# A change to a kernel

A Trainium2 kernel in raw Bass. Each change is traced through the code before it is run; then its result is given, and at the end why.

## The inputs

From the reference program:

~~~python
D_MODEL = 1024
BATCH = 1
SEQ = 512
DEPTH = 2
DEC_BATCH = 8
DEC_SEQ = 1
PAST_LEN = 512
PAGE_SIZE = 128
DEPTH_A = DEPTH // 2
DEPTH_B = DEPTH - DEPTH_A
A_HEAD = 64
A_HEADS = D_MODEL // A_HEAD
LORA_DECAY = 64
LORA_AAA = 64
LORA_MV = 32
LORA_GATE = 160
LNX_EPS = 64e-5
WINDOWS = (128, 512, 2048)
DILATIONS = (1, 4, 16)
N_GROUPS_B = len(WINDOWS)
B_HEAD = 64
B_HEADS_PER_GROUP = D_MODEL // B_HEAD
B_KV_HEADS = 4
B_REP = B_HEADS_PER_GROUP // B_KV_HEADS
QBLOCK = 128
N_BUCKETS = 32
MAX_DISTANCE = 2048
MOE_GROUPS = 4
MOE_EXPERTS_PER_GROUP = 4
MOE_EXPERTS = MOE_GROUPS * MOE_EXPERTS_PER_GROUP
MOE_TOP_K = 2
MOE_HIDDEN = 512
ALPHA = (2.0 * DEPTH) ** 0.25
BETA = (8.0 * DEPTH) ** -0.25
LN_EPS = 1e-5
kernel_name = 'yoco_rwkv7_dilated_hmoe_step'
~~~

The reference program's inputs, by name, type and shape:

~~~text
x_prompt: float32 [1, 512, 1024]
x_sample: float32 [8, 1, 1024]
state_a_wkv: float32 [1, 8, 16, 64, 64]
state_a_shift: float32 [1, 8, 1024]
cache_kv_g0: float32 [8, 128, 2, 4, 64]
cache_kv_g1: float32 [8, 512, 2, 4, 64]
cache_kv_g2: float32 [8, 512, 2, 4, 64]
ln_g: float32 [2, 2, 1024]
ln_b: float32 [2, 2, 1024]
a_mu: float32 [1, 6, 1024]
a_w_rkv: float32 [1, 3, 1024, 1024]
a_w0: float32 [1, 1024]
a_w1: float32 [1, 1024, 64]
a_w2: float32 [1, 64, 1024]
a_a0: float32 [1, 1024]
a_a1: float32 [1, 1024, 64]
a_a2: float32 [1, 64, 1024]
a_v0: float32 [0, 1024]
a_v1: float32 [0, 1024, 32]
a_v2: float32 [0, 32, 1024]
a_g1: float32 [1, 1024, 160]
a_g2: float32 [1, 160, 1024]
a_k_k: float32 [1, 1024]
a_k_a: float32 [1, 1024]
a_r_k: float32 [1, 16, 64]
a_lnx_g: float32 [1, 1024]
a_lnx_b: float32 [1, 1024]
a_w_o: float32 [1, 1024, 1024]
b_w_kv: float32 [1024, 3, 2, 4, 64]
b_w_q: float32 [1, 1024, 3072]
b_w_o: float32 [1, 1024, 1024]
rel_bias: float32 [32, 48]
moe_w_gc: float32 [2, 1024, 4]
moe_b_gc: float32 [2, 4]
moe_w_gf: float32 [2, 1024, 4, 4]
moe_b_gf: float32 [2, 4, 4]
moe_w_gate: float32 [2, 16, 1024, 512]
moe_w_up: float32 [2, 16, 1024, 512]
moe_w_down: float32 [2, 16, 512, 1024]
~~~

## The kernel

This version passes the check below. Parts that the changes do not touch are left out, as marked.

~~~python
import math
from contextlib import ExitStack
import numpy as np
import concourse.bass as bass
from concourse import mybir
F32 = mybir.dt.float32
I32 = mybir.dt.int32
U32 = mybir.dt.uint32
ACT = mybir.ActivationFunctionType
ALU = mybir.AluOpType
AX = mybir.AxisListType.X
D = 1024
# ... lines 13 to 16 left out
KT = D // 128
# ... lines 18 to 36 left out
CAP = 96
SUBS = CAP // 32
# ... lines 39 to 86 left out
def constants():
# ... lines 88 to 90 left out
    c.add("ident", np.eye(128, dtype=np.float32))
# ... lines 92 to 119 left out
class Core:
# ... lines 121 to 157 left out
    def c(self, name, rows=128):
        at, n = self.layout.at[name]
        return self.const[0:rows, at:at + n]
# ... lines 161 to 177 left out
    def take_chunk(self, pe):
        i = self.used
        pe.wait_ge(self.landed[self.slot_of[i]], self.lands_at[i])
        self.used += 1
        return self.slots[self.slot_of[i]]
# ... lines 183 to 188 left out
        self.core, self.chunks = core, chunks
    def upto(self, sp, used_here, stop, pool=range(RING)):
        core = self.core
# ... lines 192 to 194 left out
def to_feature_major(core, rows, feats, feed=None, wait=None):
    nc, ps = core.nc, core.banks
    turned, copied = core.sem("turned"), core.sem("turn_copied")
    core.used_at_block = core.used
    with nc.Block() as block:
# ... lines 200 to 204 left out
        def _(pe):
            for b in range(2 * TILES):
# ... lines 207 to 210 left out
                for q in range(4):
                    kt = 4 * half + q
                    ins = pe.transpose(ps[b % 8][:, q * 128:q * 128 + n], rows[0:n, tile, kt * 128:(kt + 1) * 128],
                                       core.c("ident")[0:n, 0:n])
# ... lines 215 to 223 left out
def time_mix_projections(core, vecs, out, kk, feed, low_dram):
    nc, ps, io = core.nc, core.banks, core.io
    with ExitStack() as own:
# ... lines 227 to 243 left out
        S = core.sem
# ... lines 245 to 255 left out
        core.used_at_block = core.used
        with nc.Block() as block:
# ... lines 258 to 293 left out
            def _(pe):
                ident = core.c("ident")
                pe.wait_ge(ident_in, 16)
                for t in range(TILES):
# ... lines 298 to 302 left out
                    for kt in range(KT):
                        bank = ps[2 * (t % 4) + kt // 4]
                        ins = pe.transpose(bank[:, (kt % 4) * 128:(kt % 4) * 128 + n], xrows[t][:, kt * 128:(kt + 1) * 128], ident[0:n, 0:n])
# ... lines 306 to 308 left out
                pe.transpose(ps[2][:, 0:104], vrows, ident[0:104, 0:104]).then_inc(vec_turned, 1)
                pe.wait_ge(shift_in, 16)
                pe.wait_ge(kept_hi, 2)
                for kt in range(KT):
                    ins = pe.transpose(ps[3][:, kt * 8:kt * 8 + 8], shrows[:, kt * 128:(kt + 1) * 128], ident[0:REQ, 0:REQ])
# ... lines 314 to 333 left out
                w = as_k(256)(core.take_chunk(pe))
# ... lines 335 to 343 left out
                for c in range(1, 4):
                    w = as_k(256)(core.take_chunk(pe))
# ... lines 346 to 370 left out
                for mt in range(KT):
                    job = WAK + 3 * mt
                    if mt % 2 == 0:
                        w = as_k(256)(core.take_chunk(pe))
# ... lines 375 to 387 left out
                for mt in range(KT):
                    if mt % 2 == 0:
                        w = as_k(256)(core.take_chunk(pe))
# ... lines 391 to 470 left out
            def _(act):
# ... lines 472 to 501 left out
                evacuate(GATE, low_ga, ACT.Sigmoid)
                evacuate(GATE + 1, low_gb, ACT.Sigmoid, rows=slice(0, 32))
# ... lines 504 to 506 left out
                for mt in range(KT):
                    job = WAK + 3 * mt
                    evacuate(job, out["w"][:, mt], ACT.Sigmoid, bias=vecs[:, 48 + mt:49 + mt])
                    evacuate(job + 1, out["a"][:, mt], ACT.Sigmoid, bias=vecs[:, 56 + mt:57 + mt])
# ... lines 511 to 526 left out
def time_mix_chunks(core, f, kk):
    nc, ps, io = core.nc, core.banks, core.io
    QUADS = PAIRS // 2
    with ExitStack() as own:
# ... lines 531 to 566 left out
        S = core.sem
# ... lines 568 to 580 left out
        ident = core.c("ident")
# ... lines 582 to 592 left out
        with nc.Block() as block:
# ... lines 594 to 616 left out
            def _(pe):
                def warm(n):
                    for i in range(n):
                        pe.matmul(ps[i % 2][:, :], ident, core.const[:, 0:512], start=True, stop=True)
# ... lines 621 to 635 left out
                def turn_t(k, l):
# ... lines 637 to 644 left out
                    for q in range(QUADS):
                        ins = pe.transpose(ps[2][:, 128 * q:128 * q + 128], Tt[k % 2][:, q], ident)
# ... lines 647 to 676 left out
                def turn_v_b(c):
                    pe.wait_ge(ks_copied, 2 * c + 2)
                    for q in range(QUADS):
                        ins = pe.transpose(ps[3][:, 128 * q:128 * q + 128], VS[c % 2][:, 2 * q:2 * q + 2], ident)
                    ins.then_inc(v_ready, 1)
                    for q in range(QUADS):
                        ins = pe.transpose(ps[4][:, 128 * q:128 * q + 128], B[c % 2][:, 2 * q:2 * q + 2], ident)
                    ins.then_inc(bt_ready, 1)
                def turn_k(c):
                    pe.wait_ge(v_copied, c + 1)
                    for q in range(QUADS):
                        ins = pe.transpose(ps[3][:, 128 * q:128 * q + 128], K[c % 2][:, 2 * q:2 * q + 2], ident)
                    ins.then_inc(kt_ready, 1)
                def turn_vector(n):
                    if n:
                        pe.wait_ge(vec_copied, 2 * n)
                    for kt in range(KT):
                        ins = pe.transpose(ps[5 + kt // 4][0:REQ, (kt % 4) * 128:(kt % 4 + 1) * 128], names[n][1][:, kt, SEQ:ROWS], ident)
# ... lines 695 to 713 left out
                def turn_w(c):
# ... lines 715 to 717 left out
                    for q in range(QUADS):
                        ins = pe.transpose(ps[7][:, 128 * q:128 * q + 128], WT[:, 2 * q:2 * q + 2], ident)
# ... lines 720 to 1000 left out
        with nc.Block() as block:
            @block.tensor
            def _(pe):
                for p in range(PAIRS):
                    ins = pe.transpose(ps[p // 4][0:64, (p % 4) * 128:(p % 4) * 128 + 128], M[:, p], core.c("ident"))
                ins.then_inc(done, 1)
                pe.wait_ge(back, 16)
                for kt in range(KT):
                    ins = pe.transpose(ps[2][:, kt * 8:kt * 8 + 8], yrows[:, kt * 128:(kt + 1) * 128], ident[0:REQ, 0:REQ])
# ... lines 1010 to 1026 left out
    nc, ps, io = core.nc, core.banks, core.io
# ... lines 1028 to 1032 left out
        S = core.sem
# ... lines 1034 to 1039 left out
        core.used_at_block = core.used
# ... lines 1041 to 1161 left out
def output_rows(core, z, rows, feed, stop):
    nc, ps = core.nc, core.banks
    mm, ev = core.sem("out_product"), core.sem("out_added")
    req, req_added = core.sem("request_product"), core.sem("request_added")
    core.used_at_block = core.used
    with nc.Block() as block:
# ... lines 1168 to 1171 left out
        def _(pe):
            job = 0
            for q in range(4):
                w = as_k(256)(core.take_chunk(pe))
# ... lines 1176 to 1201 left out
def norm_rows(core, rows, layer, which, stores, combine=None, final_rows=None, then=None):
# ... lines 1203 to 1216 left out
        core.used_at_block = core.used
# ... lines 1218 to 1309 left out
def gate_up(slot, i, q):
    return slot.rearrange("p (m k n) -> p m k n", m=2, k=2)[:, :, i, 128 * q:128 * q + 128]
def expert_layer(core, rows, x, layer, plan, feed, stop):
    nc, ps, io = core.nc, core.banks, core.io
    with ExitStack() as own:
        extra = core.sb(own, "ring_extra", [128, EXTRA, SLOT])
        core.slots = core.slots[0:RING] + [extra[:, i] for i in range(EXTRA)]
# ... lines 1317 to 1328 left out
        xT = core.sb(own, "xT", [128, KT, CAP])
        sg = core.sb(own, "sg", [128, SUBS, 128])
        hid = core.sb(own, "hid", [128, SUBS, 128])
        hT = core.sb(own, "hT", [128, SUBS, 128])
        lgT = xT[:, :, :].rearrange("p k t -> p (k t)")
        over = hid[:, :, :].rearrange("p u k -> p (u k)")[:, 0:112].rearrange("p (e k) -> p e k", e=16)
        ge = hT[:, :, :].rearrange("p u k -> p (u k)")[:, 0:16 * SPILLS].rearrange("p (w e) -> p w e", e=16)
        yo = [core.sb(own, f"yo{i}", [128, SUBS, 256]) for i in range(2)]
# ... lines 1337 to 1342 left out
        gu, sd, gd, hd = core.sem("gate_up"), core.sem("sigmoid"), core.sem("gated"), core.sem("hidden")
        ht, hc = core.sem("hidden_turned"), core.sem("hidden_copied")
        yd, yc, ys = core.sem("down"), core.sem("down_copied"), [core.sem(f"down_stored{i}") for i in range(2)]
        v = {n: core.sem("spill_" + n) for n in ("x_turned", "x_copied", "gate_up", "sigmoid", "gated", "hidden",
                                                 "turned", "h_copied", "down", "y_copied", "stored", "slot_free", "x_landed", "passed")}
        v_landed = [core.sem(f"spill_weights_landed{j}") for j in range(2)]
        core.used_at_block = core.used
        steps = {}
        turned_in = (2, 7)
# ... lines 1352 to 1354 left out
        with nc.Block() as block:
            @block.vector
            def _(dve):
# ... lines 1358 to 1362 left out
                    dve.wait_ge(d, count["n"])
                def by_tile(a):
                    return a.rearrange("p (o e) -> p o e", o=1).to_broadcast([128, TILES, a.shape[1]])
                step(dve.memset(L[:, 4, :], 0.0))
                step(dve.memset(at[:, 0, :], 0.0))
                for b in range(0, 2 * TILES, 2):
                    tile, n = b // 2, tile_rows(b // 2)
                    dve.wait_ge(turned, b + 1)
                    src = ps[b % 8][:, :].rearrange("p (q t) -> p q t", q=4)[:, :, 0:n]
                    dve.tensor_copy(x[:, 0:4, tile * 128:tile * 128 + n], src).then_inc(copied, 1)
                dve.wait_ge(lg, 1)
                dve.tensor_copy(lgT[:, 0:HALF], ps[0][:, 0:HALF]).then_inc(lgc, 1)
                dve.wait_ge(lt, 1)
                step(dve.tensor_reduce(L[:, 0:4, :], ps[2][:, :].rearrange("p (t g c) -> p t c g", t=4, g=4)[:, :, 0:20, :], AX, ALU.add))
                dve.wait_ge(lt, 2)
                step(dve.tensor_reduce(L[0:REQ, 4, :], ps[3][0:REQ, 0:128].rearrange("p (g c) -> p c g", g=4)[:, 0:20, :], AX, ALU.add))
                dve.wait_ge(core.router_landed, 16 * 8)
                step(dve.tensor_tensor(L[:, :, :], L[:, :, :], by_tile(br), ALU.add))
                Lg = L[:, :, 0:4]
                rank4 = by_tile(core.c("rank16")[:, 0:4])
                rank16 = by_tile(core.c("rank16"))
                step(dve.tensor_reduce(s[:, :, 0:1], Lg, AX, ALU.max))
                step(dve.tensor_tensor(g[:, :, :, 1], Lg, s[:, :, 0:1].to_broadcast([128, TILES, 4]), ALU.subtract), "group_logits")
                step(dve.scalar_tensor_tensor(g[:, :, :, 0], g[:, :, :, 1], 0.0, rank4, ALU.is_ge, ALU.mult))
                step(dve.tensor_reduce(s[:, :, 1:2], g[:, :, :, 0], AX, ALU.max))
                step(dve.tensor_tensor(g[:, :, :, 0], g[:, :, :, 0], s[:, :, 1:2].to_broadcast([128, TILES, 4]), ALU.is_lt))
                other = g[:, :, :, 0:1].to_broadcast([128, TILES, 4, 4])
                step(dve.scalar_tensor_tensor(le[:, 0].rearrange("p t (g e) -> p t g e", g=4), other, NEG,
                                              L[:, :, 4:20].rearrange("p t (g e) -> p t g e", g=4), ALU.mult, ALU.add))
                for k in range(2):
                    m = s[:, :, 2 + k:3 + k]
                    step(dve.tensor_reduce(m, le[:, 0], AX, ALU.max))
                    step(dve.tensor_tensor(o[:, k], le[:, 0], m.to_broadcast([128, TILES, 16]), ALU.is_equal))
                    step(dve.tensor_tensor(o[:, k], o[:, k], rank16, ALU.mult))
                    step(dve.tensor_reduce(s[:, :, 4:5], o[:, k], AX, ALU.max))
                    step(dve.tensor_tensor(o[:, k], o[:, k], s[:, :, 4:5].to_broadcast([128, TILES, 16]), ALU.is_equal))
                    if k == 0:
                        step(dve.scalar_tensor_tensor(le[:, 0], o[:, 0], 3.0 * NEG, le[:, 0], ALU.mult, ALU.add))
                step(dve.tensor_tensor(s[:, :, 5:6], s[:, :, 3:4], s[:, :, 2:3], ALU.subtract), "pair_logit")
                for k in range(2):
                    step(dve.tensor_tensor(o[:, k], o[:, k], core.c("valid").rearrange("p (t o) -> p t o", o=1).to_broadcast([128, TILES, 16]), ALU.mult))
                step(dve.tensor_tensor(o[:, 2], o[:, 0], o[:, 1], ALU.add), "selected")
                dve.wait_ge(ex, 2)
                step(dve.tensor_reduce(s[:, :, 6:7], g[:, :, :, 2], AX, ALU.add))
                step(dve.scalar_tensor_tensor(s[:, :, 6:7], s[:, :, 7:8], 1.0, s[:, :, 6:7], ALU.add, ALU.mult))
                step(dve.reciprocal(plan["weights"][:, 0, :].rearrange("p (t o) -> p t o", o=1), s[:, :, 6:7]))
                step(dve.tensor_tensor(plan["weights"][:, 1, :].rearrange("p (t o) -> p t o", o=1),
                                       plan["weights"][:, 0, :].rearrange("p (t o) -> p t o", o=1), s[:, :, 7:8], ALU.mult))
                dve.wait_ge(rk, 2)
                total = ps[5][:, 0:80].rearrange("p (t e) -> p t e", t=TILES)
                for t in range(TILES - 1):
                    step(dve.tensor_tensor(at[:, t + 1, :], total[:, t, :], at[:, t, :], ALU.add))
                step(dve.tensor_tensor(cnt[:, 0], total[:, 4, :], at[:, 4, :], ALU.add))
                step(dve.tensor_tensor(le[:, 0], ps[4][:, 0:80].rearrange("p (t e) -> p t e", t=TILES), at[:, :, :], ALU.add))
                step(dve.tensor_tensor(le[:, 0], le[:, 0], by_tile(core.c("place")), ALU.add))
                step(dve.tensor_tensor(over[:, :, :], cnt[:, 0].rearrange("p (e o) -> p e o", o=1).to_broadcast([128, 16, 7]),
                                       core.c("steps").rearrange("p (o k) -> p o k", o=1).to_broadcast([128, 16, 7]), ALU.is_gt))
                step(dve.tensor_reduce(cnt[:, 1], over[:, :, :], AX, ALU.add))
                step(dve.tensor_tensor_scan(cnt[:, 2], core.c("ones")[:, 0:16], cnt[:, 1], 0.0, ALU.mult, ALU.add))
                step(dve.tensor_tensor(cnt[:, 3], cnt[:, 2], cnt[:, 1], ALU.subtract))
                step(dve.scalar_tensor_tensor(cnt[:, 3], cnt[:, 3], float(SPILL), core.c("spilled"), ALU.mult, ALU.add))
                step(dve.tensor_tensor(le[:, 1], le[:, 0], by_tile(core.c("full")), ALU.is_ge))
                step(dve.tensor_tensor(le[:, 1], le[:, 1], by_tile(cnt[:, 3]), ALU.mult))
                step(dve.tensor_tensor(le[:, 0], le[:, 0], le[:, 1], ALU.add))
                for k in range(2):
                    step(dve.tensor_tensor(le[:, 1], le[:, 0], o[:, k], ALU.mult))
                    step(dve.tensor_reduce(sf[:, k], le[:, 1], AX, ALU.add))
                    step(dve.tensor_copy(plan["slots"][:, k, :], sf[:, k, :]), f"slots{k}")
                step(dve.tensor_tensor(ge[:, :, :], core.c("spillno").rearrange("p (w e) -> p w e", e=16),
                                       cnt[:, 2:3, :].to_broadcast([128, SPILLS, 16]), ALU.is_ge))
                step(dve.tensor_reduce(ef[:, :], ge[:, :, :], AX, ALU.add))
                step(dve.tensor_scalar(ef[:, :], ef[:, :], 15.0, None, ALU.min))
                step(dve.tensor_copy(plan["expert"][:, :], ef[:, :]))
                step(dve.tensor_copy(plan["spills"][:, :], cnt[:, 2, 15:16]), "plan")
                def take(e):
                    if e:
                        dve.wait_ge(gu, SUBS * e)
                    for h in range(2):
                        dve.wait_ge(xt, 2 * e + h + 1)
                        dve.tensor_copy(xT[:, 4 * h:4 * h + 4, :], ps[5 + h][:, :].rearrange("p (q t) -> p q t", q=4)[:, :, 0:CAP]).then_inc(xc, 1)
# ... lines 1443 to 1456 stand in the diff
                        dve.wait_ge(v["x_turned"], i + 2)
                        for h in range(2):
                            ins = dve.tensor_copy(xT[:, 4 * h:4 * h + 4, 0:SPILL], ps[5 + h][:, :].rearrange("p (q t) -> p q t", q=4)[:, :, 0:SPILL])
                            ins.then_inc(v["x_copied"], 1)
                        for u in range(2):
                            dve.wait_ge(v["sigmoid"], 2 * i + u + 1)
                            dve.tensor_tensor(sg[:, u], sg[:, u], ps[u][:, 0:128], ALU.mult).then_inc(v["gated"], 1)
                            dve.wait_ge(v["gated"], 2 * i + u + 1)
                            dve.tensor_tensor(hid[:, u], sg[:, u], ps[u][:, 128:256], ALU.mult).then_inc(v["hidden"], 1)
                        for u in range(2):
                            dve.wait_ge(v["turned"], 2 * i + u + 1)
                            dve.tensor_copy(hT[:, u], ps[turned_in[u]][:, 0:128]).then_inc(v["h_copied"], 1)
                take(0)
                for e in range(EXPERTS):
                    gated(e, 0)
                    gated(e, 1)
# ... lines 1473 to 1480 stand in the diff
                gate = io["moe_w_gate"][layer].rearrange("e (k p) n -> e p k n", p=128)
                up = io["moe_w_up"][layer].rearrange("e (k p) n -> e p k n", p=128)
                down = io["moe_w_down"][layer].rearrange("e (k p) n -> e p k n", p=128)
                half = lambda slot, m: slot[:, 1024 * m:1024 * m + 1024].rearrange("p (k n) -> p k n", k=2)
                sp.wait_ge(d, steps["plan"])
                n = spills(sp)
                with sp.Fori(0, SPILLS) as i:
                    with sp.If(i < n):
                        e = sp.value_load(plan["expert"][0:1, bass.ds(i, 1)], min_val=0, max_val=EXPERTS - 1)
                        pick = lambda w: w[bass.ds(e, 1)].rearrange("o p k n -> (o p) k n")
                        for j in range(4):
                            sp.wait_ge(v["slot_free"], 6 * i + j + 1)
                            sp.dma_start(half(v_ring[j % 2], 0), pick(gate)[:, 2 * j:2 * j + 2]).then_inc(v_landed[j % 2], 16)
                            sp.dma_start(half(v_ring[j % 2], 1), pick(up)[:, 2 * j:2 * j + 2]).then_inc(v_landed[j % 2], 16)
                            if j == 0:
                                sp.wait_ge(scat, 16 * 2 * TILES)
                                sp.wait_ge(v["x_turned"], i + 1)
                                sp.dma_start(v_x[:, :], core.expert_in[bass.ds(SPILL_AT + SPILL * i, 128), :]).then_inc(v["x_landed"], 16)
                        for j in range(2):
                            sp.wait_ge(v["slot_free"], 6 * i + 4 + j + 1)
                            sp.dma_start(v_ring[j].rearrange("p (k n) -> p k n", k=2), pick(down)[:, 2 * j:2 * j + 2]).then_inc(v_landed[j], 16)
                feed.upto(sp, 6 * EXPERTS, stop, every)
            @block.scalar
            def _(act):
                for b in range(1, 2 * TILES, 2):
                    tile, n = b // 2, tile_rows(b // 2)
                    act.wait_ge(turned, b + 1)
                    src = ps[b % 8][:, :].rearrange("p (q t) -> p q t", q=4)[:, :, 0:n]
                    act.activation(x[:, 4:8, tile * 128:tile * 128 + n], src, ACT.Copy).then_inc(copied, 1)
                act.wait_ge(lg, 2)
                act.activation(lgT[:, HALF:ROWS], ps[1][:, 0:HALF], ACT.Copy).then_inc(lgc, 1)
                act.wait_ge(d, steps["group_logits"])
                act.activation(g[:, :, :, 2], g[:, :, :, 1], ACT.Exp).then_inc(ex, 1)
                act.wait_ge(d, steps["pair_logit"])
                act.activation(s[:, :, 7:8], s[:, :, 5:6], ACT.Exp).then_inc(ex, 1)
                act.sem_inc(v["y_copied"], 2)
                act.sem_inc(v["stored"], 64)
                act.wait_ge(d, steps["plan"])
                n = spills(act)
                with act.Fori(0, SPILLS) as i:
                    with act.If(i < n):
                        for u in range(2):
                            act.wait_ge(v["gate_up"], 2 * i + u + 1)
                            act.activation(sg[:, u], ps[u][:, 0:128], ACT.Sigmoid).then_inc(v["sigmoid"], 1)
                        act.wait_ge(v["stored"], 64 * i + 64)
                        for u in range(2):
                            act.wait_ge(v["down"], 2 * i + u + 1)
                            act.activation(v_y[:, u], ps[3 + u][:, 0:256], ACT.Copy).then_inc(v["y_copied"], 1)
                        act.wait_ge(v["y_copied"], 2 * i + 4)
                        dst = out_rows(SPILL_AT + SPILL * i, 2)
                        for r in range(4):
                            act.dma_start(dst[r], v_y[32 * r:32 * r + 32, :, :]).then_inc(v["stored"], 16)
                def sigmoid(e):
                    for u in range(SUBS):
                        i = SUBS * e + u
# ... lines 1536 to 1542 stand in the diff
                    for u in range(SUBS):
                        i = SUBS * e + u
                        act.wait_ge(yd, i + 1)
                        act.activation(yo[e % 2][:, u], ps[3 + i % 2][:, 0:256], ACT.Copy).then_inc(yc, 1)
                    act.wait_ge(yc, SUBS * e + SUBS)
                    dst = out_rows(CAP * e, SUBS)
                    for r in range(4):
                        act.dma_start(dst[r], yo[e % 2][32 * r:32 * r + 32, :, :]).then_inc(ys[e % 2], 16)
                for e in range(EXPERTS + 1):
                    if e < EXPERTS:
                        sigmoid(e)
                    if e:
                        results(e - 1)
                for b in range(2):
                    act.wait_ge(ys[b], 64 * (EXPERTS // 2))
                act.wait_ge(v["stored"], 64 * n + 64)
                act.sem_inc(v["passed"], 1)
            @block.tensor
            def _(pe):
                for b in range(2 * TILES):
                    tile, half = divmod(b, 2)
                    n = tile_rows(tile)
                    if b >= 8:
                        pe.wait_ge(copied, b)
                    for q in range(4):
                        kt = 4 * half + q
                        ins = pe.transpose(ps[b % 8][:, q * 128:q * 128 + n], rows[0:n, tile, kt * 128:(kt + 1) * 128],
                                           core.c("ident")[0:n, 0:n])
                    ins.then_inc(turned, 1)
                pe.wait_ge(copied, 2 * TILES)
                pe.wait_ge(core.router_landed, 16 * 8)
                for h in range(2):
                    for j in range(2):
                        for q in range(4):
                            ins = pe.matmul(ps[h][32 * q:32 * q + 32, 0:HALF], wr[:, 2 * q + j, :], x[:, 2 * q + j, h * HALF:(h + 1) * HALF],
                                            start=j == 0, stop=j == 1)
                    ins.then_inc(lg, 1)
                pe.wait_ge(lgc, 2)
                for t in range(TILES):
                    n = tile_rows(t)
                    ins = pe.transpose(ps[2 + t // 4][0:n, (t % 4) * 128:(t % 4) * 128 + 128], lgT[:, t * 128:t * 128 + n], core.c("ident"))
                    if t >= 3:
                        ins.then_inc(lt, 1)
                pe.wait_ge(d, steps["selected"])
                chosen = o[:, 2].rearrange("p t e -> p (t e)")
                pe.matmul(ps[4][:, 0:80], core.c("earlier"), chosen, start=True, stop=True).then_inc(rk, 1)
                pe.matmul(ps[5][:, 0:80], core.c("ones"), chosen, start=True, stop=True).then_inc(rk, 1)
                def turn_x(e):
                    pe.wait_ge(xl[e % 2], 16 * (e // 2) + 16)
                    for h in range(2):
                        for q in range(4):
                            kt = 4 * h + q
                            ins = pe.transpose(ps[5 + h][:, q * 128:q * 128 + CAP], xe[e % 2][0:CAP, kt * 128:(kt + 1) * 128], core.c("ident")[0:CAP, 0:CAP])
# ... lines 1596 to 1605 stand in the diff
                n = spills(pe)
                with pe.Fori(0, SPILLS) as i:
                    with pe.If(i < n):
                        pe.wait_ge(v["x_landed"], 16 * i + 16)
                        for kt in range(KT):
                            ins = pe.transpose(ps[5 + kt // 4][:, kt % 4 * 128:kt % 4 * 128 + 128], v_x[:, kt * 128:(kt + 1) * 128], core.c("ident"))
                        ins.then_inc(v["x_turned"], 1)
                        pe.wait_ge(v["x_copied"], 2 * i + 2)
                        for j in range(4):
                            pe.wait_ge(v_landed[j % 2], 80 * i + 32 * (j // 2) + 32)
                            for u in range(2):
                                for kt in (2 * j, 2 * j + 1):
                                    for q in range(4):
                                        ins = pe.matmul(ps[u][32 * q:32 * q + 32, 0:256], xT[:, kt, 32 * u:32 * u + 32], gate_up(v_ring[j % 2], kt % 2, q),
                                                        start=kt == 0, stop=kt == KT - 1)
                                if j == 3:
                                    ins.then_inc(v["gate_up"], 1)
                            pe.drain().then_inc(v["slot_free"], 1)
                        for u in range(2):
                            pe.wait_ge(v["hidden"], 2 * i + u + 1)
                            pe.transpose(ps[turned_in[u]][:, 0:128], hid[:, u], core.c("ident")).then_inc(v["turned"], 1)
                        pe.wait_ge(v["h_copied"], 2 * i + 2)
                        pe.wait_ge(v["y_copied"], 2 * i + 2)
                        for j in range(2):
                            pe.wait_ge(v_landed[j], 80 * i + 80)
                            for u in range(2):
                                for k in (2 * j, 2 * j + 1):
                                    for r in range(4):
                                        ins = pe.matmul(ps[3 + u][32 * r:32 * r + 32, 0:256], hT[:, u, 32 * k:32 * k + 32],
                                                        v_ring[j].rearrange("p (k n) -> p k n", k=2)[:, k % 2, 256 * r:256 * r + 256],
                                                        start=k == 0, stop=k == 3)
                                if j == 1:
                                    ins.then_inc(v["down"], 1)
                            pe.drain().then_inc(v["slot_free"], 1)
# ... lines 1640 to 1657 stand in the diff
                        i = SUBS * e + u
                        pe.wait_ge(hc, i + 1)
                        if i >= 2:
                            pe.wait_ge(yc, i - 1)
                        for k in range(4):
                            for r in range(4):
                                ins = pe.matmul(ps[3 + i % 2][32 * r:32 * r + 32, 0:256], hT[:, u, 32 * k:32 * k + 32],
                                                w[k // 2][:, k % 2, 256 * r:256 * r + 256], start=k == 0, stop=k == 3)
                            if u == SUBS - 1 and k == 1:
                                ins.then_inc(core.slot_free, 1)
                        ins.then_inc(yd, 1)
                turn_x(0)
                for e in range(EXPERTS + 1):
                    if e < EXPERTS:
                        gate_and_up(e)
                        if e + 1 < EXPERTS:
                            turn_x(e + 1)
                        pe.drain().then_inc(core.slot_free, 1)
                    if e:
                        down(e - 1)
                    if e < EXPERTS:
                        for u in range(SUBS):
                            turn_hidden(e, u)
                    if e:
                        pe.drain().then_inc(core.slot_free, 1)
            @block.gpsimd
            def _(pool):
                for k in range(2):
                    pool.wait_ge(d, steps[f"slots{k}"])
                    for t in range(TILES):
                        n = tile_rows(t)
                        pool.indirect_dma_start(out=core.expert_in, out_offset=bass.IndirectOffsetOnAxis(ap=plan["slots"][0:n, k, t:t + 1], axis=0),
                                                in_=rows[0:n, t, :], in_offset=None).then_inc(scat, 16)
                pool.wait_ge(scat, 16 * 2 * TILES)
                for e in range(EXPERTS):
                    if e >= 2:
                        pool.wait_ge(xt, 2 * (e - 2) + 2)
                    pool.dma_start(xe[e % 2][0:CAP, :], core.expert_in[CAP * e:CAP * e + CAP, :]).then_inc(xl[e % 2], 16)
        core.slots = core.slots[0:RING]
def moe(core, rows, x, layer, stores, feed, stop, next_stop):
    with ExitStack() as own:
        plan = {"slots": core.sb(own, "slots", [128, 2, TILES], I32), "weights": core.sb(own, "weights", [128, 2, TILES]),
                "expert": core.sb(own, "expert", [128, SPILLS], I32), "spills": core.sb(own, "spills", [128, 1], I32)}
        expert_layer(core, rows, x, layer, plan, feed, stop)
        norm_rows(core, rows, layer, 1, stores, plan, then=(feed, next_stop))
def shared_kv(core, x, feed, kF, v0, vcl, bias):
    nc, ps, io = core.nc, core.banks, core.io
    outs = (io["kv_g0_prompt"], io["kv_g1_prompt"], io["kv_g2_prompt"])
    souts = (io["kv_g0_sample"], io["kv_g1_sample"], io["kv_g2_sample"])
    core.used_at_block = core.used
    with ExitStack() as own:
        kv = core.sb(own, "kv", [128, TILES, 1536])
        mm, ev, tr, tc = core.sem("kv_product"), core.sem("kv_copied"), core.sem("k_turned"), core.sem("k_copied")
        st, vl = core.sem("kv_stored"), core.sem("v_landed")
        req, req_added = core.sem("kv_request_product"), core.sem("kv_request_added")
        with nc.Block() as block:
            @block.gpsimd
            def _(pool):
                bias.store(pool)
            @block.sync
            def _(sp):
                feed.upto(sp, 6, KV_END)
                feed.upto(sp, 6, KV_END + 2, range(2))
                sp.wait_ge(st, 16 * 12)
                for g in range(2):
                    for c in range(4):
                        src = outs[1 + g][0].rearrange("(i c) s n d -> c i s (n d)", c=4)[c, :, 1, :]
                        sp.dma_start(vcl[:, g, c, :], src).then_inc(vl, 16)
                sp.wait_ge(vl, 128)
            @block.tensor
            def _(pe):
                job = 0
                for q in range(6):
                    w = as_k(256)(core.take_chunk(pe))
                    for t in range(4):
                        if job >= 6:
                            pe.wait_ge(ev, job - 5)
                        for kt in range(KT):
                            ins = pe.matmul(ps[job % 6][:, 0:256], x[:, kt, t * 128:(t + 1) * 128], w[:, kt, :], start=kt == 0, stop=kt == KT - 1)
                        ins.then_inc(mm, 1)
# ... lines 1738 to 1744 left out
                for g in range(3):
                    pe.wait_ge(ev, 24)
                    for a in range(2):
                        for t in range(TILES):
# ... lines 1749 to 1751 left out
                            pe.transpose(ps[6 + job % 2][:, 0:n], kv[0:n, t, g * 512 + a * 128:g * 512 + a * 128 + 128],
                                         core.c("ident")[0:n, 0:n]).then_inc(tr, 1)
# ... lines 1754 to 1795 left out
        self.core, self.ac, self.rel = core, ac, rel
# ... lines 1797 to 1807 left out
        for g, (lo, hi, _) in enumerate(self.parts):
# ... lines 1809 to 1813 left out
        for g, (lo, hi, _) in enumerate(self.parts):
            dve.tensor_copy(self.v[:, lo:hi], self.core.banks[g][0:HEADS, 0:hi - lo])
    def store(self, pool):
        for g, (lo, hi, _) in enumerate(self.parts):
# ... lines 1818 to 1831 left out
def decode_and_prompt_attention(core, ac, qF, kF, v0, vcl, rel, bias, z, feed, rows):
    nc, ps, io = core.nc, core.banks, core.io
# ... lines 1834 to 1836 left out
    core.used_at_block = core.used
    by_row = lambda slot: slot.rearrange("p (r c) -> p r c", r=REQ)
    KT = core.slots[2].rearrange("p (j k) -> p j k", j=16)
# ... lines 1840 to 1843 left out
    with ExitStack() as own:
# ... lines 1845 to 1859 left out
        kt, kc, qb, sr = core.sem("keys_turned"), core.sem("keys_copied"), core.sem("masked_q"), core.sem("dec_scores")
# ... lines 1861 to 1865 left out
        with nc.Block() as block:
# ... lines 1867 to 1895 left out
            def _(pe):
                def turn_keys(g, i):
# ... lines 1898 to 1900 left out
                    for j in range(4 if g < 2 else 16):
                        r, a = divmod(4 * i + j if g < 2 else j, 2)
                        n = nk[g]
                        ins = pe.transpose(ps[6][:, j * n:j * n + n], keys[g][0:n, r, a * 128:(a + 1) * 128], core.c("ident")[0:n, 0:n])
# ... lines 1905 to 1920 left out
                def dec_turn():
                    pe.wait_ge(rd, 1)
                    for i, (lo, hi) in enumerate(((0, 128), (128, 256), (256, 312))):
                        ins = pe.transpose(ps[7][0:hi - lo, 128 * i:128 * i + 128], Ar[:, lo:hi], core.c("ident"))
# ... lines 1925 to 1936 left out
                def dec_pick():
                    pe.wait_ge(r2, 1)
                    pick = core.c("ident").rearrange("p (n q h l) -> p q l n h", n=KVH, q=REQ, h=2)
# ... lines 1940 to 1960 left out
                def turn(p):
                    j = pairs[p][2]
                    w = 32 * (j + 1)
                    for s in range(2):
# ... lines 1965 to 1971 left out
                        for k in range(1 if j == 0 else 0, 2):
                            pe.transpose(o[:, k * 128:(k + 1) * 128], t[:, k * 128:(k + 1) * 128], core.c("ident"))
                        for k in range(2):
                            ins = pe.transpose(o[0:w, (2 + k) * 128:(3 + k) * 128], t[:, 256 + k * w:256 + (k + 1) * w], core.c("ident"))
# ... lines 1976 to 2000 left out
                for q in range(12):
                    w = core.take_chunk(pe).rearrange("p (k r c) -> p k r c", k=8, r=2)
# ... lines 2003 to 2203 left out
        core = Core(nc, st, io)
# ... lines 2205 to 2270 left out
~~~

## The check

Each version is built for the chip and then run in the instruction-level simulator with its race detector on. The run must end, and the outputs must be finite and agree with the reference within bounds. A version can fail by a data race, a semaphore race, a deadlock, NaN or inf, wrong values, a read of memory that it has not written, or a refusal by the build. The simulator fills memory that was never written with NaN and refuses most reads of bytes that still belong to an earlier tile. The race detector takes semaphore waits and drains, with what follows from them, as order. Queue order serves between TensorE's matmuls and transposes, except in the row-tile case below; on another engine it does not order a compute instruction's write after an earlier compute instruction's read, whatever the distance. It also counts as data races, when nothing orders them, two engines on one PSUM bank and 32-partition quadrant, reads included; two matmuls from different row tiles of one tiling mode into one bank and quadrant; and two Pool instructions in which different Q7 cores both read or both write the same 16 partitions, the cores being counted from each operand's start partition. A wait on an engine's compute instruction covers its earlier compute instructions. Most reads of SBUF or PSUM bytes last written under another tensor's name are refused, padding included.

## Change 1, to the kernel above

~~~diff
--- before.py
+++ after.py
@@ -1443,14 +1443,14 @@
                 def gated(e, u):
                     i = SUBS * e + u
                     dve.wait_ge(sd, i + 1)
-                    dve.tensor_tensor(sg[:, u], sg[:, u], ps[i % 2][:, 0:128], ALU.mult).then_inc(gd, 1)
+                    dve.tensor_tensor(sg[:, u], sg[:, u], ps[u][:, 0:128], ALU.mult).then_inc(gd, 1)
                     dve.wait_ge(gd, i + 1)
                     if e:
                         dve.wait_ge(ht, i - SUBS + 1)
-                    dve.tensor_tensor(hid[:, u], sg[:, u], ps[i % 2][:, 128:256], ALU.mult).then_inc(hd, 1)
-                def take_hidden(e, u):
-                    dve.wait_ge(ht, SUBS * e + u + 1)
-                    dve.tensor_copy(hT[:, u], ps[turned_in[(SUBS * e + u) % 2]][:, 0:128]).then_inc(hc, 1)
+                    dve.tensor_tensor(hid[:, u], sg[:, u], ps[u][:, 128:256], ALU.mult).then_inc(hd, 1)
+                def take_hidden(e):
+                    dve.wait_ge(ht, SUBS * e + SUBS)
+                    dve.tensor_copy(hT[:, :, :], ps[7][:, 0:128 * SUBS].rearrange("p (u k) -> p u k", u=SUBS)).then_inc(hc, SUBS)
                 n = spills(dve)
                 with dve.Fori(0, SPILLS) as i:
                     with dve.If(i < n):
@@ -1473,8 +1473,7 @@
                     if e + 1 < EXPERTS:
                         take(e + 1)
                     gated(e, 2)
-                    for u in range(SUBS):
-                        take_hidden(e, u)
+                    take_hidden(e)
             @block.sync
             def _(sp):
                 feed.upto(sp, 0, stop, every)
@@ -1536,7 +1535,7 @@
                         act.wait_ge(gu, i + 1)
                         if e:
                             act.wait_ge(hd, i - SUBS + 1)
-                        act.activation(sg[:, u], ps[i % 2][:, 0:128], ACT.Sigmoid).then_inc(sd, 1)
+                        act.activation(sg[:, u], ps[u][:, 0:128], ACT.Sigmoid).then_inc(sd, 1)
                 def results(e):
                     if e >= 2:
                         act.wait_ge(ys[e % 2], 64 * (e // 2))
@@ -1596,10 +1595,10 @@
                         ins.then_inc(xt, 1)
                 def turn_hidden(e, u):
                     i = SUBS * e + u
-                    if i >= 2:
-                        pe.wait_ge(hc, i - 1)
+                    if e:
+                        pe.wait_ge(hc, SUBS * e)
                     pe.wait_ge(hd, i + 1)
-                    pe.transpose(ps[turned_in[i % 2]][:, 0:128], hid[:, u], core.c("ident")).then_inc(ht, 1)
+                    pe.transpose(ps[7][:, 128 * u:128 * u + 128], hid[:, u], core.c("ident")).then_inc(ht, 1)
                 pe.sem_inc(v["x_turned"], 1)
                 pe.sem_inc(v["slot_free"], 2)
                 pe.wait_ge(d, steps["plan"])
@@ -1640,18 +1639,19 @@
                 pe.wait_ge(v["y_copied"], 2 * n + 2)
                 def gate_and_up(e):
                     pe.wait_ge(xc, 2 * e + 2)
-                    w = [core.take_chunk(pe) for _ in range(4)]
-                    for u in range(SUBS):
-                        i = SUBS * e + u
-                        if i >= 2:
-                            pe.wait_ge(hd, i - 1)
-                        for kt in range(KT):
+                    if e:
+                        pe.wait_ge(hd, SUBS * e)
+                    for kt in range(KT):
+                        if kt % 2 == 0:
+                            w = core.take_chunk(pe)
+                        for u in range(SUBS):
                             for q in range(4):
-                                ins = pe.matmul(ps[i % 2][32 * q:32 * q + 32, 0:256], xT[:, kt, 32 * u:32 * u + 32], gate_up(w[kt // 2], kt % 2, q),
+                                ins = pe.matmul(ps[u][32 * q:32 * q + 32, 0:256], xT[:, kt, 32 * u:32 * u + 32], gate_up(w, kt % 2, q),
                                                 start=kt == 0, stop=kt == KT - 1)
                             if u == SUBS - 1 and kt in (1, 3, 5):
                                 ins.then_inc(core.slot_free, 1)
-                        ins.then_inc(gu, 1)
+                            if kt == KT - 1:
+                                ins.then_inc(gu, 1)
                 def down(e):
                     w = [core.take_chunk(pe).rearrange("p (k n) -> p k n", k=2) for _ in range(2)]
                     for u in range(SUBS):
~~~

### Trace

1. Diff, in order.
 - `gated`: reads `ps[u]` instead of `ps[i % 2]`, so banks 0, 1, 2.
 - `take_hidden(e)`: one copy of `ps[7][:, 0:384]` into all of `hT`, `hc` rising by `SUBS` (96 // 32 = 3) at once.
 - DVE expert loop: one `take_hidden` call instead of three.
 - `sigmoid`: reads `ps[u]`.
 - `turn_hidden`: writes bank 7 at column 128u and waits `hc` >= 3e instead of i - 1.
 - `gate_and_up`: `kt` outermost, `u` inside, chunks taken at even `kt`, one `hd` >= 3e wait, `gu` raised at `kt == 7`.

2. `gated` and `sigmoid` on banks 0 to 2. The PE writes `ps[u][32 * q:32 * q + 32, 0:256]`, and the last of 8 x 4 matmuls on that bank, q = 3 at kt = 7, carries `gu`. For e = 0, gu goes 1, 2, 3 after banks 0, 1, 2 finish. ACT waits `gu` >= i + 1: bank 0 is read at gu = 1 while the PE is still in banks 1 and 2, which are different banks. Bank 1 is read at 2, bank 2 at 3. DVE reads bank u after `sd` >= i + 1, hence after ACT's read of that bank; ACT's next sigmoid is on another bank. No engine pair shares a bank here.

3. Can the PE rewrite bank u for expert e + 1 under a reader? `pe.wait_ge(hd, SUBS * e)`: for e = 1 the value is 3, for e = 15 it is 45. The `hd` increment comes from the second multiply, the last reader of bank u, and follows ACT's sigmoid through `sd`. The three increments of one expert come in DVE order. The old per-sub wait is replaced by one that is at least as strong.

4. Bank 2 is new for gate/up. Who held it earlier? The router transposes wrote `ps[2]`, and a DVE `tensor_reduce` read it before `steps["selected"]`, which the PE awaited. The spill loop still uses `turned_in = (2, 7)`: the PE transposes there, DVE copies with `v["h_copied"]`, and the PE waits `v["h_copied"]` >= 2i + 2 before its spill down products. So after the last spill trip both bank 2 and bank 7 are free, and gate_and_up(0) follows in PE order. With n = 0 only the router use exists. `turn_x` uses 5 and 6, `down` uses 3 + i % 2, so no main-loop user meets bank 2.

5. Accumulation. Twelve groups are now open at once, four each in banks 0, 1 and 2. Does one `start` wipe another's bits? The Trainium skill on PSUM says the first matmul's clear covers its own 2 KiB bank times the quadrants written. At kt = 0 each of the 12 (bank, quadrant) pairs is started once, and kt = 1 to 7 add. Different banks do not disturb each other, and the four q are different quadrants. All matmuls use 128 contraction rows, so no row tiles arise.

6. Chunks. `if kt % 2 == 0: w = core.take_chunk(pe)` at kt = 0, 2, 4, 6 takes four, in the old order; `gate_up(w, kt % 2, q)` selects half 0 or 1 of the current chunk, as `w[kt // 2]` did. `slot_free` rises at u = 2, kt = 1, 3, 5. At kt = 1, u = 2 the chunk has served all three subs, and nothing reads it later. The fourth rises at the drain after `turn_x`. The total is four per expert, then two for the chunks of `down`, unchanged. The kt = 7 instruction carries only `gu`, so no instruction gets two increments. Taking chunks later asks less of the ring than the old up-front take, and the release order is the same, so the feed cannot starve on it.

7. `xT`. `take(e + 1)` overwrites it after `gu` >= 3(e + 1). With kt outermost, is every `xT` read over then? The third increment is on u = 2, kt = 7, q = 3, the final matmul of the expert. Closed. `turn_x(e + 1)` overwrites banks 5 and 6 only after gate_and_up(e) awaited `xc` >= 2e + 2.

8. Bank 7. For expert e the transposes write columns 0:128, 128:256 and 256:384, 1536 bytes in a 2048-byte bank. DVE's copy waits `ht` >= 3e + 3, so after all three: for e = 0 at 3, for e = 7 at 24, for e = 15 at 48. Next expert: `hc` >= 3(e + 1) before the first transpose, so the copy is over. The clears by transposes leave data in place and nothing accumulates. The earlier spill reader is closed in step 4.

9. `hT`. The copy has output [128, 3, 128] and input `p (u k) -> p u k` with u = 3: the same shape, with only one PSUM input, legal on VectorE. Prior readers are the matmuls of `down(e - 1)`, issued ahead of `turn_hidden(e, ·)`; `ht` from the transposes covers earlier PE instructions. For e = 0 the spill products are earlier PE work too. `down(e)` waits `hc` >= 3e + u + 1; the single jump from 3e to 3e + 3 satisfies all three, with all bytes written.

10. The +3 increment. The Trainium skill gives compute semaphores increments of 1, while DMA ones are 16. Does a 3 on a `tensor_copy` fail at build? `then_inc` takes a count argument, and every waiter compares with >=. The skill does not spell out a refusal for other counts; this remains the one point that printed lines do not settle.

11. `hid` and `sg`. `gated` writes `hid[:, u]` after `ht` >= i - 2, the transposition of the previous expert's same sub. ACT writes `sg[:, u]` after `hd` >= i - 2, the last read of it. Both counts are unchanged, and each sub still increments once.

12. Deadlock, middle trip e = 7. The PE runs gate_and_up(7), turn_x(8), down(6), turn_hidden(7, 0..2), gate_and_up(8). DVE runs gated(7, 0), gated(7, 1), take(8), gated(7, 2), take_hidden(7). `take(8)` needs gu = 24 and xt = 18, both issued before down(6). down(6) needs hc up to 21, from take_hidden(6), which needs ht = 21, issued in trip 6. turn_hidden(7, 2) needs hd = 24 from gated(7, 2), which does not need take_hidden(7). ACT finishes sigmoid(7), needing hd up to 21, then results(6), which feeds `yc` to down(6). No cycle. First trip: e = 0 skips the hd, hc and ht waits that stand under `if e`. Last: trip 16 does only down(15), needing hc = 48 from take_hidden(15), whose transposes ended trip 15.

13. Forecast. No unordered access or cycle is found. The riskiest new access is bank 2 shared between the spill turn and gate/up, closed by the PE's wait on `v["h_copied"]`. The `hc` step of 3 is the remaining doubt. A pass is expected.

Verdict before the run: it passes the check (chance of passing: 91 in 100).

### Result

The version passed the check. It also gave the right result on a Trainium2 chip.

## Why change 1 passed

A near version failed with a data race:

~~~text
PsumBankConflict: PSUM bank conflict (core 0): DVE READ(bank7) and the earlier PE WRITE(bank7) both use PSUM bank 7, partitions 0-31, and nothing orders them: the earlier instruction is PE instruction #3760 and engine DVE is only synchronized with PE instructions through #3759.
Prior Instruction I-7870 :  PE Matmult wait:S[hidden_215]>=2 out=[dt.float32@bank7_set+128:[[512, 128], [1, 128]]] in=[dt.float32@const_1_set:[[1949, 128], [1, 128]], dt.float32@hid_191_set+128:[[384, 128], [1, 128]]] start_tensor_calc=True stop_tensor_calc=True is_transpose=True tile_size=(128, 128) tile_position=(0, 0)  update:S[hidden_turned_216]++1
[cut]
~~~

From that version to this one:

~~~diff
--- before.py
+++ after.py
@@ -1449,7 +1449,7 @@
                         dve.wait_ge(ht, i - SUBS + 1)
                     dve.tensor_tensor(hid[:, u], sg[:, u], ps[u][:, 128:256], ALU.mult).then_inc(hd, 1)
-                def take_hidden(e, u):
-                    dve.wait_ge(ht, SUBS * e + u + 1)
-                    dve.tensor_copy(hT[:, u], ps[7][:, 128 * u:128 * u + 128]).then_inc(hc, 1)
+                def take_hidden(e):
+                    dve.wait_ge(ht, SUBS * e + SUBS)
+                    dve.tensor_copy(hT[:, :, :], ps[7][:, 0:128 * SUBS].rearrange("p (u k) -> p u k", u=SUBS)).then_inc(hc, SUBS)
                 n = spills(dve)
                 with dve.Fori(0, SPILLS) as i:
@@ -1474,6 +1474,5 @@
                         take(e + 1)
                     gated(e, 2)
-                    for u in range(SUBS):
-                        take_hidden(e, u)
+                    take_hidden(e)
             @block.sync
             def _(sp):
~~~

The place most easily broken is PSUM bank 7. `turn_hidden` puts three transposes at `ps[7][:, 128 * u:128 * u + 128]`, disjoint columns of one bank over the same partitions, and VectorE copies them out. Disjoint columns give no protection: the rule, from the Trainium skill's PSUM page, is that two engines may not use one bank and 32-partition quadrant at once, whichever columns they touch.

`dve.wait_ge(ht, SUBS * e + SUBS)` holds the copy until all three transposes are done. In the other direction, `pe.wait_ge(hc, SUBS * e)` holds the next expert's first transpose until the copy is over.

The near version waited `ht` >= `SUBS * e + u + 1` and copied one sub at a time. Its message names the pair's later-column write: out `bank7_set+128`, waiting `hidden_215` >= 2, which is u = 1 of expert 0. DVE was synchronized only through #3759, and #3760 wrote the same bank. The DVE read is therefore likely the copy of u = 0, released by `ht` >= 1. The passing version's single copy cannot start there, and its `hc` step of 3 still meets every wait in `down`.

The trace in hindsight. The forecast was right. Step 8 decided it: the copy waits `ht` >= 3e + 3 (3, 24 and 48 for e = 0, 7 and 15), and the next expert's first transpose waits `hc` >= 3(e + 1).

Step 3 is false in "at least as strong": for e = 1 the removed waits were `hd` >= 2, 3, 4 and the new one is 3, so it is weaker for u = 2. It suffices because bank 2's previous reader is sub 2 of expert 0, whose second multiply brings `hd` to 3.

Step 4 is false in "With n = 0 only the router use exists": the row transposes at the start of the block write `ps[b % 8]`, so b = 2 also used bank 2. That does no harm, since the PE waits `copied` >= `2 * TILES` before the router products.

The result settles step 10's doubt: `then_inc(hc, SUBS)` with 3 was built and ran, in the simulator and on the chip. Step 13 ranked bank 2 as the riskiest access, while the near run broke on bank 7.

To carry over. When several TensorE outputs are packed into one PSUM bank at different columns, check that the reader on another engine waits for the last write into that bank, not only for the columns it reads, and that the next writer waits for that reader.
